# A change to a kernel

A Trainium2 kernel in raw Bass. Each change is traced through the code before it is run; then its result is given, and at the end why.

## The inputs

From the reference program:

~~~python
D_MODEL = 1024
BATCH = 1
SEQ = 512
DEPTH = 1
CTX_LEN = 256
GRID_W = 64
CHUNK = 64
EPS = 1e-6
GLA_HEADS = 4
GLA_DK = 64
GLA_DV = 128
GLA_INNER = GLA_HEADS * GLA_DV
GLA_RANK = 16
GLA_GATE_NORM = 16.0
SSD_HEADS = 8
SSD_P = 64
SSD_N = 64
SSD_GROUPS = 2
SSD_INNER = SSD_HEADS * SSD_P
SSD_CONV_DIM = SSD_INNER + 2 * SSD_GROUPS * SSD_N
CONV_K = 3
D_MIX = GLA_INNER + SSD_INNER
D_FF = -(-8 * D_MODEL // (3 * 256)) * 256
PROJ_SIZES = (GLA_HEADS * GLA_DK, GLA_HEADS * GLA_DK, GLA_INNER, GLA_INNER, 2 * GLA_RANK,
              SSD_INNER, SSD_CONV_DIM, 2 * SSD_HEADS)
D_IN_PROJ = sum(PROJ_SIZES)
PROJ_SPLITS = tuple(int(s) for s in np.cumsum(PROJ_SIZES)[:-1])
DEPTH_2 = 2
N_BRANCH = 4
BRANCH_WIDTH = 256
HEAD_DIM = 64
N_HEADS = BRANCH_WIDTH // HEAD_DIM
MLA_Q_RANK = 256
MLA_KV_RANK = 128
MLA_NOPE_DIM = 64
MLA_ROPE_DIM = 32
MLA_V_DIM = BRANCH_WIDTH // N_HEADS
ROPE_BASE = 10000.0
CONV_CH = BRANCH_WIDTH
CONV_WIDTH = 31
FORGET_BIAS_INIT = 3.0
TOP_K = 2
def setup_inputs(seed=0):
    out = dict(first_inputs(seed))
    for name, value in second_inputs(seed + 1).items():
        if name != "x":
            out[name + "_2"] = value
    return out
def setup_inputs(seed=0):
    import zlib
    import numpy as np
    out = dict(_drawn_inputs(seed))
    spreads = {}
    factors = {'conv_b': 4.02,
     'gla_bg_f': 2.769,
     'gla_bg_b': 2.969,
     'b_gate_2': 8.0,
     'b_forget_2': 56.232,
     'mla_q_norm_2': 8.0,
     'mla_kv_norm_2': 8.0,
     'conv_b_2': 6.546,
     'conv_ln_g_2': 7.291,
     'conv_ln_b_2': 8.0,
     'b_router_group_2': 4.623,
     'b_router_expert_2': 6.121}
    for name, (base, spread) in spreads.items():
        noise = np.random.default_rng([zlib.crc32(name.encode()), seed]).standard_normal(out[name].shape)
        drawn = base * np.exp(spread * noise) if base else spread * noise
        out[name] = jnp.asarray(drawn.astype(out[name].dtype))
    for name, factor in factors.items():
        out[name] = (out[name] * factor).astype(out[name].dtype)
    return out
~~~

## The kernel

This version passes the check below. Parts that the changes do not touch are left out, as marked.

~~~python
from contextlib import ExitStack, contextmanager
import numpy as np
import concourse.bass as bass
from concourse import mybir
F32 = mybir.dt.float32
F32R = mybir.dt.float32r
I32 = mybir.dt.int32
U32 = mybir.dt.uint32
ALU = mybir.AluOpType
ACT = mybir.ActivationFunctionType
AX = mybir.AxisListType
P = 128
D = 1024
KD = D // P
LAT, CTX = 512, 256
LT, CT = LAT // P, CTX // P
# ... lines 17 to 32 left out
H2 = 4
MD = 96
RD = 16
ARENA = 25000
CW = 31
# ... lines 38 to 53 left out
def build(nc, t):
    with ExitStack() as ctx:
# ... lines 56 to 61 left out
        def S(name):
            table = ring_sems if name in RING else layer_sems if inside["now"] else block_sems
            if name not in table:
                spare = [s for n, s in block_sems.items() if n not in taken] if table is layer_sems else []
                if spare:
                    n = next(n for n in block_sems if n not in taken)
                    taken.add(n)
                    table[name] = block_sems[n]
                else:
                    table[name] = ctx.enter_context(nc.semaphore(name if table is not layer_sems else "layer_" + name))
            return table[name]
# ... lines 73 to 83 left out
        ps = ctx.enter_context(nc.psum_tensor("banks", [P, 8, HB], F32))
# ... lines 85 to 93 left out
        ident_r = sb("ident", [P, P], F32R)
        ident = ident_r[:, :].bitcast(F32)
# ... lines 96 to 101 left out
        causal_r = sb("causal", [P, P], F32R)
# ... lines 103 to 107 left out
        stat = sb("stat", [P, 64])
# ... lines 109 to 124 left out
        def rendezvous(eng, name):
            passed[name] = passed.get(name, 0) + 1
            eng.drain().then_inc(S("stage_done"), 1)
            eng.wait_ge(S("stage_done"), 4 * passed[name])
# ... lines 129 to 143 left out
        def mm3(out, terms, start, stop):
            terms = list(terms)
            for i, (lh, ll, rh, rl) in enumerate(terms):
                nc.tensor.matmul(out, lh, rh, start=start and i == 0, stop=False)
                nc.tensor.matmul(out, lh, rl, start=False, stop=False)
                last = nc.tensor.matmul(out, ll, rh, start=False, stop=stop and i == len(terms) - 1)
            return last
# ... lines 151 to 168 left out
        def parts_hi(act, name, hi, src):
            for h, x in zip(hi, src):
                nc.scalar.activation(h, x, ACT.Copy).then_inc(S(name + "_hi"), 1)
        def parts_lo(dve, name, hi, src, lo, at=0):
            for i, (h, x, l) in enumerate(zip(hi, src, lo)):
                dve.wait_ge(S(name + "_hi"), at + i + 1)
                nc.vector.tensor_tensor(l, x, h.bitcast(F32), ALU.subtract).then_inc(S(name + "_lo"), 1)
# ... lines 176 to 188 left out
        def A(at, *shape):
            return cut(at, *shape)[0]
# ... lines 191 to 269 left out
        hT_lat = [hT[:, k, 0:LAT] for k in range(KD)]
# ... lines 271 to 276 left out
        def consts_pool(pool):
            g = nc.gpsimd
            ident, causal = A(24000, P), A(24128, P)
# ... lines 280 to 467 left out
        def modulated(chunk):
            def write(k, t0, w, src):
                r = 48 if t0 >= LT else 0
                return nc.scalar.activation(hT[:, k, t0 * P:t0 * P + w], src, ACT.Identity,
                                            scale=cols[:, r + 8 * (chunk + 1) + k:r + 8 * (chunk + 1) + k + 1],
                                            bias=cols[:, r + 8 * chunk + k:r + 8 * chunk + k + 1])
# ... lines 474 to 479 left out
        tok_of = lambda i: slice(i * P, (i + 1) * P)
# ... lines 481 to 659 left out
        def proj_dve(dve):
            V = nc.vector
            def conv_step(n):
# ... lines 663 to 675 left out
                else:
# ... lines 677 to 683 left out
                    done = dve.drain()
# ... lines 685 to 979 left out
        def merge_act(act):
            A_ = nc.scalar.activation
            def rooted(i):
# ... lines 983 to 989 left out
                A_(mstat[:, 28 + 6 * i:30 + 6 * i], mstat[:, 6 * i + 4:6 * i + 6], ACT.Sqrt, bias=eps_a[:, :], scale=1.0 / 256).then_inc(S("merge_rms"), 1)
# ... lines 991 to 997 left out
        def o_turned(act, i):
            for b in range(2):
                act.wait_ge(S("o_turn_acc"), 2 * i + b + 1)
                nc.scalar.activation(hT[:, 4 * b:4 * b + 4, tok_of(i)], ps[:, 2 * i + b, :].rearrange("p (k n) -> p k n", n=P), ACT.Copy).then_inc(S("o_turn_free"), 1)
# ... lines 1002 to 1006 left out
        def out_pe(pe):
            def turned(i):
                pe.wait_ge(S("merged"), i + 1)
                for k in range(KD):
                    last = nc.tensor.transpose(ps[:, 2 * i + k // 4, (k % 4) * P:(k % 4 + 1) * P], o_mix[:, i, k * P:(k + 1) * P], ident[:, :])
                    if k % 4 == 3:
                        last.then_inc(S("o_turn_acc"), 1)
            def product(i):
                pe.wait_ge(S("o_turn_free"), 2 * i + 2)
                for j in range(2):
                    if i == 0:
                        landed(pe, N_OUT + j, 0)
                    mm(ps[:, 2 * i + j, :], [(hT[:, k, tok_of(i)], slot(N_OUT + j)[:, k, :]) for k in range(KD)]).then_inc(S("mix_acc"), 1)
# ... lines 1020 to 1025 left out
            pe.sem_inc(S("unit_used"), 2)
# ... lines 1027 to 1045 left out
        def post_root(act, name, i):
            nc.scalar.activation(stat[:, 40 + i:41 + i], stat[:, 36 + i:37 + i], ACT.Identity, bias=eps_a[:, :], scale=1.0 / D)
            act.drain()
            nc.scalar.activation(stat[:, 8 + i:9 + i], stat[:, 32 + i:33 + i], ACT.Sqrt, bias=stat[:, 40 + i:41 + i], scale=1.0 / D).then_inc(S(name + "_rms"), 1)
# ... lines 1050 to 1058 left out
        def out_act(act):
            def modulated_tile(i):
                for k in range(KD):
                    if k % 4 == 0:
                        act.wait_ge(S("ffn_turn_acc"), 2 * i + k // 4 + 1)
                    last = nc.scalar.activation(hT[:, k, tok_of(i)], ps[:, 2 * i + k // 4, (k % 4) * P:(k % 4 + 1) * P], ACT.Identity,
                                                scale=cols[:, 32 + k:33 + k], bias=cols[:, 24 + k:25 + k])
                    if k % 4 == 3:
                        last.then_inc(S("ffn_turn_free"), 1)
            for i in range(LT):
# ... lines 1069 to 1077 left out
                nc.scalar.activation(stat[:, 20 + i:21 + i], stat[:, i:i + 1], ACT.Sqrt, bias=eps_a[:, :], scale=1.0 / D).then_inc(S("ffn_rms"), 1)
# ... lines 1079 to 1083 left out
        def out_dve(dve):
            V = nc.vector
            def hat(i):
# ... lines 1087 to 1089 left out
                V.tensor_scalar(xf_hat[:, i, :], x_res[:, i, :], stat[:, 24 + i:25 + i], None, ALU.mult).then_inc(S("ffn_hat"), 1)
            def parts(i):
                for b in range(2):
# ... lines 1093 to 1096 left out
                    V.tensor_tensor(hT_r[:, at, tok_of(i)], hT[:, at, tok_of(i)], up_x_all[:, at, tok_of(i)].bitcast(F32), ALU.subtract).then_inc(S("up_x_lo"), 1)
# ... lines 1098 to 1116 left out
        def up_pe(pe):
            pe.wait_ge(S("up_x_lo"), 2 * LT)
            for it, u in rounds(pe, UP, SLOTS):
                n, r = up_chunk(it, u)
                for q in range(4):
# ... lines 1122 to 1132 left out
                    if q < 3:
                        last.then_inc(S("unit_used"), 1)
                pe.drain().then_inc(S("unit_used"), 1)
# ... lines 1136 to 1172 left out
        def down_pe(pe):
            for k in range(FT):
# ... lines 1175 to 1182 left out
                if k < FT - 1:
                    last.then_inc(S("unit_used"), 1)
# ... lines 1185 to 1197 left out
        def down_act(act):
            for k in range(FT):
                act.wait_ge(S("unit_used"), U_DN + k + 1)
# ... lines 1201 to 1214 left out
        yT = A(0, 4, 2, LAT)
        ln_row = A(4096, 2, D)
# ... lines 1217 to 1230 stand in the diff
        s_v = A(9216, LT, H2, P)
        f_q = A(11264, H2, LAT)
        f_k = A(13312, 2, LAT)
        f_v = A(14336, LT, H2, P)
        hp = A(16384, 2, LAT + CW - 1)
        c_acc = A(5120, 2, LAT)
        c_sig = A(18492, 2, LAT)
        c_sq = c_sig
# ... lines 1239 to 1244 left out
        F_LOW = 32
        F_ROWS = F_LOW + H2
        f_row = A_r(17468, LAT)
        f_pick = A_r(4608, H2, P)
        fox_p = A(16384, 2, LAT)
        fox_pt = [A(6144, LT, LAT), A(8192, LT, LAT)]
        px_hi = [A_r(1024 + LAT * k, LAT) for k in range(4)] + [A_r(19516 + LAT * k, LAT) for k in range(4)]
        px_lo = [A_r(3072 + LAT * k, LAT) for k in range(2)] + [A_r(20540 + LAT * k, LAT) for k in range(2, KD)]
# ... lines 1253 to 1351 left out
        def yb_open_pool(pool):
            for c in range(2):
                nc.gpsimd.dma_start(y_rows[2 * LAT:2 * LAT + 1, 0:P], ident[0:1, :]).then_inc(S(f"yb_out{c}"), 16)
# ... lines 1355 to 1362 left out
        def rope_pe(pe):
            pe.wait_ge(S("pos_float"), 1)
            nc.tensor.transpose(ps[:, 6, 0:LT], pos_f[:, :], ident[0:LT, 0:LT]).then_inc(S("pos_acc"), 1)
# ... lines 1366 to 1392 left out
        def layer_const_act(act, lay, j):
# ... lines 1394 to 1398 left out
            else:
                act.dma_start(f_bias[:, :], at_layer("b_forget_2", lay).broadcast_to([P, H2])).then_inc(S("rows_in"), 16)
# ... lines 1401 to 1411 left out
        def mla_pe(pe, R):
            def z0_tile(i):
                if i >= 2:
                    pe.wait_ge(S("z0_hat"), i - 1)
                mm(ps[:, 4 + i % 2, 0:420], [(hT[:, k, tok_of(i)], slot(N_Z0)[:, k, 0:420]) for k in range(KD)]).then_inc(S("z0_acc"), 1)
# ... lines 1417 to 1423 left out
            def uq_tile(i):
# ... lines 1425 to 1427 left out
                mm(ps[:, 2, 0:384], [(cq_t[:, k, tok_of(i)], slot(N_UQ)[:, k, 0:384]) for k in range(2)]).then_inc(S("uq_acc"), 1)
                mm(ps[:, 3, :], [(ckv_t[:, tok_of(i)], slot(N_UQ)[:, 2, :])]).then_inc(S("uq_acc"), 1)
# ... lines 1430 to 1442 left out
            pe.sem_inc(S("unit_used"), 2)
# ... lines 1444 to 1446 left out
            nc.tensor.transpose(ps[:, 7, 0:103], rows_tmp[0:103, :], ident[0:103, 0:103]).then_inc(S("c2_acc"), 1)
# ... lines 1448 to 1460 left out
            qk_turned(1)
            uq_tile(3)
# ... lines 1463 to 1475 stand in the diff
            def latent(i):
                act.wait_ge(S("z0_turn_acc"), i + 1)
                for k in range(3):
                    dst = (cq_t[:, k, :] if k < 2 else ckv_t)[:, tok_of(i)]
                    last = A_(dst, ps[:, i % 2, k * P:(k + 1) * P], ACT.Identity, scale=c2[:, k:k + 1])
                last.then_inc(S("z0_turn_free"), 1)
            def heads_out(i):
                act.wait_ge(S("uq_acc"), 2 * i + 1)
                A_(q_raw[:, i, :, :], ps[:, 2, 0:384].rearrange("p (h d) -> p h d", h=H2), ACT.Copy).then_inc(S("uq_out"), 1)
                act.wait_ge(S("uq_acc"), 2 * i + 2)
                kv = ps[:, 3, :].rearrange("p (h d) -> p h d", h=H2)
                A_(k_raw[:, i, :, 0:64], kv[:, :, 0:64], ACT.Copy)
                for e in range(2):
                    last = A_(v_mla[:, i, e::2, 64 * e:64 * (e + 1)], kv[:, e::2, 64:128], ACT.Copy)
                last.then_inc(S("uq_out"), 1)
            def q_turned(i):
                act.wait_ge(S("mqk_acc"), 2 * i + 1)
# ... lines 1493 to 1500 stand in the diff
            act.wait_ge(S("v_zero"), 1)
            heads_out(0)
# ... lines 1503 to 1508 left out
            latent(3)
            heads_out(2)
# ... lines 1511 to 1520 stand in the diff
                V.reciprocal(stat[:, 16 + 2 * i:18 + 2 * i], stat[:, 8 + 2 * i:10 + 2 * i])
                dve.drain()
                z = ps[:, 4 + i % 2, :]
                V.tensor_scalar(z0[:, i, 0:256], z[:, 0:256], stat[:, 16 + 2 * i:17 + 2 * i], None, ALU.mult)
                V.tensor_scalar(z0[:, i, 256:384], z[:, 256:384], stat[:, 17 + 2 * i:18 + 2 * i], None, ALU.mult).then_inc(S("z0_hat"), 1)
            def k_rope(i):
                cos, sin = rope[:, 0, i, :], rope[:, 1, i, :]
                k1, k2 = z0[:, i, 384:400], z0[:, i, 400:416]
                t = [k_tmp[:, i, j, :] for j in range(4)]
# ... lines 1530 to 1532 left out
                t = [x[:, None, :].to_broadcast([P, H2, RD]) for x in t]
                V.tensor_tensor(k_raw[:, i, :, 64:80], t[0], t[1], ALU.subtract)
                V.tensor_tensor(k_raw[:, i, :, 80:96], t[2], t[3], ALU.add)
            def q_rope(i):
                dve.wait_ge(S("uq_out"), 2 * i + 1)
                cos, sin = (rope[:, j, i, None, :].to_broadcast([P, H2, RD]) for j in range(2))
                q1, q2 = q_raw[:, i, :, 64:80], q_raw[:, i, :, 80:96]
# ... lines 1540 to 1544 left out
                V.tensor_tensor(q2, t[2], t[3], ALU.add)
                dve.drain().then_inc(S("roped"), 1)
            def k_turned(i):
# ... lines 1548 to 1559 stand in the diff
            z0_scaled(3)
            k_rope(3)
            k_turned(0)
            q_rope(1)
            dve.wait_ge(S("rows_in"), 8 * 16)
            V.tensor_tensor(f_log[:, :, :], z0[:, :, 416:420], f_bias[:, None, :].to_broadcast([P, LT, H2]), ALU.add).then_inc(S("f_biased"), 1)
            q_rope(2)
# ... lines 1567 to 1572 stand in the diff
            act.wait_ge(S("f_biased"), 1)
            A_(f_tmp[:, :, :], f_log[:, :, :], ACT.Abs)
            act.drain()
            A_(f_tmp[:, :, :], f_tmp[:, :, :], ACT.Exp, scale=-1.0)
            act.drain()
            A_(stat[:, 32:48], f_tmp[:, :, :].rearrange("p a b -> p (a b)"), ACT.Ln, bias=one_c[:, :]).then_inc(S("f_ln"), 1)
        def forget_dve(dve):
            V = nc.vector
            dve.wait_ge(S("f_ln"), 1)
            ft = f_tmp[:, :, :].rearrange("p a b -> p (a b)")
            fl = f_log[:, :, :].rearrange("p a b -> p (a b)")
            u, v = stat[:, 48:64], stat[:, 16:32]
            V.tensor_scalar(u, ft, 1.0, None, ALU.add)
            V.tensor_tensor(v, ft, ft, ALU.mult)
            dve.drain()
            V.tensor_scalar(u, u, -1.0, 1e-30, ALU.add, ALU.max)
            V.tensor_tensor(v, ft, v, ALU.subtract)
            dve.drain()
            V.reciprocal(u, u)
            dve.drain()
            V.tensor_tensor(u, u, ft, ALU.mult)
            dve.drain()
            V.tensor_tensor(u, u, stat[:, 32:48], ALU.mult)
            dve.drain()
            V.tensor_tensor(u, u, v, ALU.max)
            dve.drain()
            V.scalar_tensor_tensor(fl, fl, 0.0, u, ALU.min, ALU.subtract)
        UNITS = H2 * LT
        def soft_pe(pe, nm, q, k, v, p, pt, row=None):
            def scores(u):
                h, i = divmod(u, LT)
                w = (i + 1) * P
                if u >= 2:
                    pe.wait_ge(S(nm + "_exp"), u - 1)
                out = ps[:, u % 2, 0:w]
                nc.tensor.matmul(out, q(h, i), k(h, w), start=True, stop=False)
                if row is not None:
                    nc.tensor.matmul(out, f_pick[0:F_ROWS, h, :], row[0:F_ROWS, 0:w], start=False, stop=False)
                nc.tensor.matmul(ps[:, u % 2, w - P:w], ident_r[:, :], causal_r[:, :], start=False, stop=True).then_inc(S(nm + "_acc"), 1)
            def values(h):
                pe.wait_ge(S(nm + "_ptc"), LT * (h + 1))
                for j in range(LT):
                    last = nc.tensor.matmul(ps[:, 4 + h // 2, j * P:LAT], v[:, j, h, :], pt[h % 2][:, j, j * P:LAT],
                                            start=(h % 2 == 0 and j == 0), stop=(h % 2 == 1 and j == LT - 1))
                last.then_inc(S(nm + "_pv"), 1)
            scores(0)
            for u in range(UNITS + 1):
                if u + 1 < UNITS:
                    scores(u + 1)
                if not u:
                    continue
                n = u - 1
                h, i = divmod(n, LT)
                if n >= 2:
                    pe.wait_ge(S(nm + "_ptc"), n - 1)
                pe.wait_ge(S(nm + "_pn"), n + 1)
                for j in range(i + 1):
                    last = nc.tensor.transpose(ps[:, 2 + n % 2, j * P:(j + 1) * P], p[:, n % 2, j * P:(j + 1) * P], ident[:, :])
                last.then_inc(S(nm + "_tr"), 1)
                if i == 1 and h:
                    values(h - 1)
            values(H2 - 1)
        def soft_act(act, nm, p, pt, scale, branch, joint):
            def turned(u):
                h, i = divmod(u, LT)
                act.wait_ge(S(nm + "_tr"), u + 1)
                if h >= 2:
                    act.wait_ge(S(nm + "_pv"), h - 1)
                nc.scalar.activation(pt[h % 2][:, 0:i + 1, tok_of(i)], ps[:, 2 + u % 2, 0:(i + 1) * P].rearrange("p (a b) -> p a b", b=P),
                                     ACT.Copy).then_inc(S(nm + "_ptc"), 1)
            for u in range(UNITS + 2):
                if u < UNITS:
                    w = (u % LT + 1) * P
                    act.wait_ge(S(nm + "_max"), u + 1)
                    if u >= 2:
                        act.wait_ge(S(nm + "_tr"), u - 1)
                    c = u % 2
                    nc.scalar.activation(p[:, c, 0:w], ps[:, c, 0:w], ACT.Exp, scale=scale, bias=stat[:, c:c + 1],
# ... lines 1651 to 1658 stand in the diff
                nc.scalar.activation(yT[:, branch, r, :], ps[:, 4 + r, :], ACT.Copy)
        def soft_dve(dve, nm, p, scale, joint):
            V = nc.vector
            for u in range(UNITS + 1):
                c = u % 2
                if u < UNITS:
                    dve.wait_ge(S(nm + "_acc"), u + 1)
                    V.tensor_reduce(stat[:, 4 + c:5 + c], ps[:, c, 0:(u % LT + 1) * P], AX.X, ALU.max)
                    dve.drain()
                    V.tensor_scalar(stat[:, c:c + 1], stat[:, 4 + c:5 + c], -scale, None, ALU.mult).then_inc(S(nm + "_max"), 1)
                if u:
                    w, c = ((u - 1) % LT + 1) * P, 1 - c
                    dve.wait_ge(S(nm + "_exp"), u)
                    V.reciprocal(stat[:, 6 + c:7 + c], stat[:, 2 + c:3 + c])
# ... lines 1673 to 1685 stand in the diff
            split_hi(act, N_GT, 0, R, (U_GT, 0))
        def gate_first_dve(dve):
# ... lines 1688 to 1693 stand in the diff
                    if c == 0:
# ... lines 1695 to 1712 stand in the diff
            for q in range(1, 4):
                split(c, q)
            if c < last:
                split(c + 1, 0)
        def pj_split_act(act, R):
            return lambda c, q: split_hi(act, N_CV + c, q, R, (4 * c + q, q))
        def pj_split_dve(dve):
            return lambda c, q: split_lo(dve, N_CV + c, q, (4 * c + q, q))
# ... lines 1721 to 1737 stand in the diff
                            A_(q[r, 2 * j + e, :], ps[r, b, :], ACT.Copy, scale=0.125)
# ... lines 1739 to 1784 stand in the diff
                for k in range(2):
                    col = c2[:, 35 + 2 * w + k:36 + 2 * w + k]
                    if w == 0:
                        V.tensor_scalar(c_acc[:, k, :], hp[:, k, 0:LAT], col, c2[:, 97 + k:98 + k], ALU.mult, ALU.add)
                    else:
# ... lines 1790 to 1799 stand in the diff
            nc.gpsimd.tensor_copy(f_pick[F_LOW:F_ROWS, :, :], ident[F_LOW:F_ROWS, F_LOW:F_ROWS, None].to_broadcast([H2, H2, P]))
            pool.drain().then_inc(S("pj_zero"), 1)
# ... lines 1802 to 1815 left out
        def conv_root_act(act):
# ... lines 1817 to 1819 left out
            nc.scalar.activation(c_rs, c_rs, ACT.Exp, scale=-0.5).then_inc(S("cv_std"), 1)
        def conv_hat_dve(dve):
            dve.wait_ge(S("cv_std"), 1)
            nc.vector.tensor_tensor(c_acc, c_acc, c_rs[:, None, :].to_broadcast([P, 2, LAT]), ALU.mult).then_inc(S("glu_hat"), 1)
        def conv_silu_act(act):
            act.wait_ge(S("glu_hat"), 1)
            for k in range(2):
                nc.scalar.activation(yT[:, 2, k, :], c_acc[:, k, :], ACT.Silu, scale=c2[:, 99 + k:100 + k],
                                     bias=c2[:, 101 + k:102 + k])
# ... lines 1829 to 1833 left out
        def fsum_act(act):
            act.wait_ge(S("fsum_acc"), 1)
            nc.scalar.activation(f_row[0:H2, :], ps[0:H2, SMALL_BANK, :], ACT.Copy, scale=-1.0).then_inc(S("f_row_out"), 1)
        def fsum_dve(dve):
            dve.wait_ge(S("f_row_out"), 1)
            nc.vector.scalar_tensor_tensor(f_row[F_LOW:F_ROWS, :], ps[0:H2, SMALL_BANK, :], -1.0, f_row[0:H2, :].bitcast(F32), ALU.mult, ALU.subtract).then_inc(S("f_row_out"), 1)
# ... lines 1840 to 1847 left out
        def sb_pe(pe):
# ... lines 1849 to 1873 left out
            def values(s):
                r, k, q0 = sb_step(s)
                pe.wait_ge(S("sb_exp"), s + 1)
                if s == LT:
                    pe.wait_ge(S("cv_std"), 1)
                for e in range(2):
                    cuts = [(0, P), (P, LAT - q0)] if e == 0 and k < LT - 1 else [(0, LAT - q0)]
                    for a, b in cuts:
                        last = nc.tensor.matmul(ps[:, 4 + r, q0 + a:q0 + b], s_v[:, k, 2 * r + e, :], sb_a[:, s % 2, e, q0 + a:q0 + b],
                                                start=(e == 0 and k == LT - 1), stop=(e == 1 and k == 0))
                last.then_inc(S("sb_pv"), 1)
# ... lines 1885 to 1887 left out
            for s in range(SB_STEPS):
                stays(s)
                if s + 2 < SB_STEPS:
# ... lines 1891 to 1899 stand in the diff
            A_ = nc.scalar.activation
            nc.scalar.preload_act_table_set(EXP_LN)
            for s in range(SB_STEPS + 1):
                if s < SB_STEPS:
# ... lines 1904 to 1910 left out
                    A_(tt, tt, ACT.Exp, scale=-1.0)
                    act.drain()
                    A_(tt, tt, ACT.Ln, bias=one_c[:, :]).then_inc(S("sb_ln"), 1)
                if s:
                    r, k, q0 = sb_step(s - 1)
                    a = sb_a[:, (s - 1) % 2, :, q0:LAT]
                    act.wait_ge(S("sb_log"), s)
# ... lines 1918 to 1924 stand in the diff
                    A_(yT[:, 1, 0, :], ps[:, 4, :], ACT.Copy)
            act.wait_ge(S("sb_pv"), SB_STEPS)
            A_(yT[:, 1, 1, :], ps[:, 5, :], ACT.Copy)
        def sb_dve(dve):
            V = nc.vector
            for s in range(SB_STEPS):
# ... lines 1931 to 1944 left out
                    V.tensor_tensor(sb_later[0][:, :, 0:P], sb_sp[1][:, :, P:2 * P], sb_sp[2][:, :, 0:P], ALU.add)
                    V.tensor_tensor(sb_later[0][:, :, P:2 * P], sb_sp[1][:, :, 2 * P:3 * P], sb_later[1], ALU.add).then_inc(S("sb_later"), 1)
# ... lines 1947 to 1957 stand in the diff
            for j in range(8):
                n, c0 = N_GT + j, 2468 + j * HB
# ... lines 1960 to 1964 left out
        def gate_pe(pe, R):
            for j in range(8):
                br, half = divmod(j, 2)
                n = N_GT + j
                for q in range(4):
# ... lines 1970 to 1984 left out
                    if q < 3:
                        last.then_inc(S("unit_used"), 1)
                pe.drain().then_inc(S("unit_used"), 1)
                pe.drain().then_inc(S("chunk_free"), 1)
            pe.wait_ge(S("gt_free"), 32)
            for q in range(4):
# ... lines 1991 to 1997 left out
                if q < 3:
                    last.then_inc(S("unit_used"), 1)
# ... lines 2000 to 2031 left out
        def gate_act(act, lay, R):
            def split(c, q):
                split_hi(act, N_GT + c, q, R, (U_GT + 4 * c + q, q))
# ... lines 2035 to 2044 left out
            def branch_parts(j):
                if j == 0:
                    act.wait_ge(S("wbr_in"), 4 * 16)
                if j % 2 == 0:
                    nc.scalar.activation(yb_hi, yT[:, j // 2, :, :], ACT.Copy).then_inc(S("br_hi"), 1)
                nc.scalar.activation(wb_hi, wb_cols(w_br, j), ACT.Copy).then_inc(S("br_hi"), 1)
            for j in range(8):
# ... lines 2052 to 2054 left out
                for d in range(4):
# ... lines 2056 to 2060 left out
                    nc.scalar.activation(gate_s[:, g % 2, :], ps[:, d, :], ACT.Sigmoid, bias=c2[:, col:col + 1]).then_inc(S("gt_sig"), 1)
# ... lines 2062 to 2069 left out
        def gate_dve(dve):
            V = nc.vector
            def split(c, q):
                split_lo(dve, N_GT + c, q, (U_GT + 4 * c + q, q))
# ... lines 2074 to 2079 left out
            def branch_parts(j):
                if j % 2 == 0:
                    dve.wait_ge(S("br_hi"), branch_at(j))
                    V.tensor_tensor(yT_lo[:, j // 2, :, :], yT[:, j // 2, :, :], yb_hi.bitcast(F32), ALU.subtract).then_inc(S("br_lo"), 1)
# ... lines 2084 to 2118 left out
        def ln2_act(act):
            def turned(i):
                act.dma_start(t["out"][0][tok_of(i), :], x_res[:, i, :]).then_inc(S("out_done"), 16)
                x_turn_act(act, "x_turn", i, 4 + 2 * (i % 2))
            for i in range(LT):
                act.wait_ge(S("ln2_var"), i + 1)
                nc.scalar.activation(stat[:, i:i + 1], mv[:, i, 1:2], ACT.Sqrt, bias=eps_b[:, :]).then_inc(S("ln2_std"), 1)
# ... lines 2126 to 2137 left out
        def ln_tile(dve, which, i):
# ... lines 2139 to 2146 left out
            V.scalar_tensor_tensor(x, x, stat[:, 8 + i:9 + i], ln_row[:, 1, :], ALU.mult, ALU.add).then_inc(S(which + "_rows"), 1)
# ... lines 2148 to 2152 left out
        def route_act(act, lay):
            A_ = nc.scalar.activation
            def shifted(i):
                act.wait_ge(S("lg_tok"), i + 1)
                A_(lgT[0:36, tok_of(i)], ps[0:36, 6 + i % 2, 0:P], ACT.Identity, bias=b_rt[0:36, 0:1]).then_inc(S("lg_bias"), 1)
            act.wait_ge(S("wrt_in"), 4 * 16)
            for i in range(LT):
                act.wait_ge(S("ln1_var"), i + 1)
                A_(stat[:, i:i + 1], mv[:, i, 1:2], ACT.Sqrt, bias=eps_b[:, :]).then_inc(S("ln1_std"), 1)
# ... lines 2162 to 2164 left out
                A_(hT[:, :, tok_of(i)], ps[:, 2 * (i % 2):2 * (i % 2) + 2, :].rearrange("p a (b n) -> p (a b) n", n=P), ACT.Copy).then_inc(S("m_copied"), 1)
# ... lines 2166 to 2170 left out
            A_(gex, gex, ACT.Exp).then_inc(S("lg_exp"), 1)
            act.wait_ge(S("e_diff"), 1)
            A_(e_w[:, 1, :], e_w[:, 1, :], ACT.Exp).then_inc(S("e_exp"), 1)
        def route_pe(pe):
# ... lines 2175 to 2182 left out
            def logits(i):
# ... lines 2184 to 2186 left out
                mm(ps[0:36, 6 + i % 2, 0:P], [(w_rt[:, k, :], hT[:, k, tok_of(i)]) for k in range(KD)]).then_inc(S("lg_tok"), 1)
# ... lines 2188 to 2741 left out
        def _(sp):
# ... lines 2743 to 2754 left out
        def _(pe):
# ... lines 2756 to 2774 left out
            with in_layer("pe"):
                for lay in layers("pe"):
# ... lines 2777 to 2784 stand in the diff
                    rendezvous(pe, "pe")
                    soft_pe(pe, "fox", lambda h, i: f_q[:, h, tok_of(i)], lambda h, w: f_k[:, h // 2, 0:w], f_v, fox_p, fox_pt, f_row)
# ... lines 2787 to 2794 left out
        def _(act):
# ... lines 2796 to 2815 left out
            set_back(act, "act", 0)
            act.sem_inc(S("out_done"), 1)
# ... lines 2818 to 2826 stand in the diff
                    sb_act(act)
                    rendezvous(act, "act")
                    soft_act(act, "fox", fox_p, fox_pt, 1.0, 3, lambda e: gate_first_act(e, R))
# ... lines 2830 to 2839 left out
        def _(dve):
# ... lines 2841 to 2860 left out
            set_back(dve, "dve", 0)
            with in_layer("dve"):
# ... lines 2863 to 2870 stand in the diff
                    rendezvous(dve, "dve")
                    soft_dve(dve, "fox", fox_p, 1.0, gate_first_dve)
# ... lines 2873 to 2881 left out
        def _(pool):
# ... lines 2883 to 2889 left out
            for _ in range(3):
# ... lines 2891 to 2895 left out
            for _ in range(2):
                rendezvous(pool, "pool")
# ... lines 2898 to 2905 stand in the diff
                    rendezvous(pool, "pool")
                    outside = [n for n in layer_sems if n.startswith(EARLY) or n.startswith(LATE)]
# ... lines 2908 to 2934 left out
~~~

## The check

Each version is built for the chip and then run in the instruction-level simulator with its race detector on. The run must end, and the outputs must be finite and agree with the reference within bounds. A version can fail by a data race, a semaphore race, a deadlock, NaN or inf, wrong values, a read of memory that it has not written, or a refusal by the build. The simulator fills memory that was never written with NaN and refuses most reads of bytes that still belong to an earlier tile.

## Change 1, to the kernel above

~~~diff
--- before.py
+++ after.py
@@ -1217,14 +1217,15 @@
         z0 = A(6144, LT, 420)
         cq_t = A(7824, 2, LAT)
         ckv_t = A(8848, LAT)
-        q_raw = A(9360, LT, H2, MD)
-        k_raw = A(10896, LT, H2, MD)
-        v_mla = A(12432, LT, H2, P)
-        mq_t = A(14480, H2, LAT)
-        mk_t = A(16528, H2, LAT)
-        rope_t = A(18576, 4, 256)
-        mla_p = A(19600, 2, LAT)
-        mla_pt = [A(20624, LT, LAT), A(22672, LT, LAT)]
+        q_raw = A(16384, LT, H2, MD)
+        k_raw = A(17920, LT, H2, MD)
+        v_mla = A(10240, LT, H2, P)
+        mq_t = A(12288, H2, LAT)
+        mk_t = A(14336, H2, LAT)
+        rope_t = A(4096, 4, 256)
+        mla_junk = A(5120, 2, LAT)
+        mla_p = A(6144, 2, LAT)
+        mla_pt = A(7168, LT, LAT)
         rows_tmp = A(24720, P)
         s_q = A(6144, H2, LAT)
         s_k = A(8192, 2, LAT)
@@ -1463,13 +1464,13 @@
             pe.drain().then_inc(S("chunk_free"), 1)
             qk_turned(2)
             qk_turned(3)
-        def mla_act(act, lay):
+        def mla_act(act, lay, R):
             A_ = nc.scalar.activation
             def z0_root(i):
                 act.wait_ge(S("z0_acc"), i + 1)
                 z = ps[:, 4 + i % 2, :]
-                A_(mla_p[:, 0, 0:256], z[:, 0:256], ACT.Square, scale=1.0 / 16, accum_out=stat[:, 2 * i:2 * i + 1])
-                A_(mla_p[:, 1, 0:128], z[:, 256:384], ACT.Square, scale=128 ** -0.5, accum_out=stat[:, 2 * i + 1:2 * i + 2])
+                A_(mla_junk[:, 0, 0:256], z[:, 0:256], ACT.Square, scale=1.0 / 16, accum_out=stat[:, 2 * i:2 * i + 1])
+                A_(mla_junk[:, 1, 0:128], z[:, 256:384], ACT.Square, scale=128 ** -0.5, accum_out=stat[:, 2 * i + 1:2 * i + 2])
                 A_(z0[:, i, 384:420], z[:, 384:420], ACT.Copy)
                 act.drain()
                 A_(stat[:, 8 + 2 * i:10 + 2 * i], stat[:, 2 * i:2 * i + 2], ACT.Sqrt, bias=eps_b[:, :]).then_inc(S("z0_rms"), 1)
@@ -1493,8 +1494,11 @@
                 A_(mq_t[0:MD, :, tok_of(i)], ps[0:MD, 6, :].rearrange("p (h n) -> p h n", n=P), ACT.Copy).then_inc(S("mqk_qfree"), 1)
             for j in range(len(const_rows) + 2):
                 layer_const_act(act, lay, j)
+            parts_hi(act, "px", px_hi[0:4], hT_lat[0:4])
             z0_root(0)
+            parts_hi(act, "px", px_hi[4:6], hT_lat[4:6])
             z0_root(1)
+            parts_hi(act, "px", px_hi[6:], hT_lat[6:])
             act.wait_ge(S("c2_full"), 1)
             latent(0)
             z0_root(2)
@@ -1511,10 +1515,11 @@
             q_turned(1)
             heads_out(3)
             q_turned(2)
+            pj_first_act(act, R)
             q_turned(3)
         def mla_dve(dve):
             V = nc.vector
-            k_tmp = mla_p[:, 1, 256:512].rearrange("p (i j n) -> p i j n", i=LT, j=4)
+            k_tmp = mla_junk[:, 1, 256:512].rearrange("p (i j n) -> p i j n", i=LT, j=4)
             q_tmp = rope_t.rearrange("p j (i h n) -> p i j h n", i=LT, h=H2)
             def z0_scaled(i):
                 dve.wait_ge(S("z0_rms"), i + 1)
@@ -1548,12 +1553,15 @@
                 dve.wait_ge(S("mqk_acc"), 2 * i + 2)
                 V.tensor_copy(mk_t[0:MD, :, tok_of(i)], ps[0:MD, 7, :].rearrange("p (h n) -> p h n", n=P)).then_inc(S("mqk_kfree"), 1)
             V.memset(v_mla, 0.0).then_inc(S("v_zero"), 1)
+            parts_lo(dve, "px", px_hi[0:4], hT_lat[0:4], px_lo[0:4])
             z0_scaled(0)
             k_rope(0)
             dve.wait_ge(S("c2_acc"), 1)
             V.tensor_copy(c2, ps[:, 7, 0:103]).then_inc(S("c2_full"), 1)
+            parts_lo(dve, "px", px_hi[4:6], hT_lat[4:6], px_lo[4:6], 4)
             z0_scaled(1)
             k_rope(1)
+            parts_lo(dve, "px", px_hi[6:], hT_lat[6:], px_lo[6:], 6)
             z0_scaled(2)
             k_rope(2)
             q_rope(0)
@@ -1567,6 +1575,7 @@
             k_turned(1)
             q_rope(3)
             k_turned(2)
+            pj_first_dve(dve)
             k_turned(3)
         def forget_act(act):
             A_ = nc.scalar.activation
@@ -1651,8 +1660,6 @@
                                          accum_out=stat[:, 2 + c:3 + c]).then_inc(S(nm + "_exp"), 1)
                 if u >= 2:
                     turned(u - 2)
-            if nm == "mla":
-                forget_act(act)
             joint(act)
             for r in range(2):
                 act.wait_ge(S(nm + "_pv"), 2 * r + 2)
@@ -1673,13 +1680,9 @@
                     dve.drain()
                     V.tensor_scalar(p[:, c, 0:w], p[:, c, 0:w], stat[:, 6 + c:7 + c], None, ALU.mult).then_inc(S(nm + "_pn"), 1)
             joint(dve)
-            if nm == "mla":
-                forget_dve(dve)
         def pj_first_act(act, R):
-            parts_hi(act, "px", px_hi[0:2], hT_lat[0:2])
             split_hi(act, N_CV, 0, R, (0, 0))
         def pj_first_dve(dve):
-            parts_lo(dve, "px", px_hi[0:2], hT_lat[0:2], px_lo[0:2])
             split_lo(dve, N_CV, 0, (0, 0))
         def gate_first_act(act, R):
             parts_hi(act, "gx", gx_hi[0:2], hT_lat[0:2])
@@ -1688,6 +1691,78 @@
             parts_lo(dve, "gx", gx_hi[0:2], hT_lat[0:2], hT_lo[0:2])
             split_lo(dve, N_GT, 0, (U_GT, 0))
         pj_jobs = ((N_CV, (2, 3, 0, 1)), (N_SB, (0, 1, 2, 3)), (N_VV, None), (N_FX, (0, 1, 2, 3)))
+        PJ_BANK = (0, 0, 4, 0)
+        SHARED = 8 * LT
+        SCORE_BANK, TURN_BANK, VALUE_BANK = 4, 6, 7
+        def soft_at(tile):
+            return [u for u in range(UNITS + 3) if 4 * u // 3 == tile]
+        def mla_step_pe(pe, u):
+            def scores(u):
+                h, i = divmod(u, LT)
+                w = (i + 1) * P
+                if u >= 2:
+                    pe.wait_ge(S("mla_exp"), u - 1)
+                out = ps[:, SCORE_BANK + u % 2, :]
+                nc.tensor.matmul(out[:, 0:w], mq_t[0:MD, h, tok_of(i)], mk_t[0:MD, h, 0:w], start=True, stop=False)
+                nc.tensor.matmul(out[:, w - P:w], ident_r[:, :], causal_r[:, :], start=False, stop=True).then_inc(S("mla_acc"), 1)
+            def turned(n):
+                if n:
+                    pe.wait_ge(S("mla_ptc"), n)
+                pe.wait_ge(S("mla_pn"), n + 1)
+                for j in range(n % LT + 1):
+                    last = nc.tensor.transpose(ps[:, TURN_BANK, j * P:(j + 1) * P], mla_p[:, n % 2, j * P:(j + 1) * P], ident[:, :])
+                last.then_inc(S("mla_tr"), 1)
+            def values(h):
+                pe.wait_ge(S("mla_ptc"), LT * (h + 1))
+                if h == 2:
+                    pe.wait_ge(S("mla_y"), 1)
+                for j in range(LT):
+                    last = nc.tensor.matmul(ps[:, VALUE_BANK, j * P:LAT], v_mla[:, j, h, :], mla_pt[:, j, j * P:LAT],
+                                            start=(h % 2 == 0 and j == 0), stop=(h % 2 == 1 and j == LT - 1))
+                last.then_inc(S("mla_pv"), 1)
+            if u == 0:
+                scores(0)
+            if u + 1 < UNITS:
+                scores(u + 1)
+            if LT < u < UNITS and u % LT == 1:
+                values(u // LT - 1)
+            if 1 <= u <= UNITS:
+                turned(u - 1)
+            if u == UNITS + 2:
+                values(H2 - 1)
+        def mla_step_act(act, u):
+            if u < UNITS:
+                w, c = (u % LT + 1) * P, u % 2
+                act.wait_ge(S("mla_max"), u + 1)
+                if u >= 2:
+                    act.wait_ge(S("mla_tr"), u - 1)
+                nc.scalar.activation(mla_p[:, c, 0:w], ps[:, SCORE_BANK + c, 0:w], ACT.Exp, scale=MD ** -0.5, bias=stat[:, c:c + 1],
+                                     accum_out=stat[:, 2 + c:3 + c]).then_inc(S("mla_exp"), 1)
+            if 2 <= u < UNITS + 2:
+                h, i = divmod(u - 2, LT)
+                act.wait_ge(S("mla_tr"), u - 1)
+                if h:
+                    act.wait_ge(S("mla_pv"), h)
+                nc.scalar.activation(mla_pt[:, 0:i + 1, tok_of(i)], ps[:, TURN_BANK, 0:(i + 1) * P].rearrange("p (a b) -> p a b", b=P),
+                                     ACT.Copy).then_inc(S("mla_ptc"), 1)
+            if u in (2 * LT + 2, UNITS + 2):
+                r = u // UNITS
+                act.wait_ge(S("mla_pv"), 2 * r + 2)
+                nc.scalar.activation(yT[:, 0, r, :], ps[:, VALUE_BANK, :], ACT.Copy).then_inc(S("mla_y"), 1)
+        def mla_step_dve(dve, u):
+            V = nc.vector
+            c = u % 2
+            if u < UNITS:
+                dve.wait_ge(S("mla_acc"), u + 1)
+                V.tensor_reduce(stat[:, 4 + c:5 + c], ps[:, SCORE_BANK + c, 0:(u % LT + 1) * P], AX.X, ALU.max)
+                dve.drain()
+                V.tensor_scalar(stat[:, c:c + 1], stat[:, 4 + c:5 + c], -MD ** -0.5, None, ALU.mult).then_inc(S("mla_max"), 1)
+            if 1 <= u <= UNITS:
+                w, c = ((u - 1) % LT + 1) * P, 1 - c
+                dve.wait_ge(S("mla_exp"), u)
+                V.reciprocal(stat[:, 6 + c:7 + c], stat[:, 2 + c:3 + c])
+                dve.drain()
+                V.tensor_scalar(mla_p[:, c, 0:w], mla_p[:, c, 0:w], stat[:, 6 + c:7 + c], None, ALU.mult).then_inc(S("mla_pn"), 1)
         def pj_pe(pe, R):
             for c, (n, tiles) in enumerate(pj_jobs):
                 for q in range(4):
@@ -1695,18 +1770,23 @@
                         pe.wait_ge(S("px_lo"), 2 * q + 2)
                     pe.wait_ge(S("unit_lo"), 4 * c + q + 1)
                     for m, j in enumerate(tiles or range(LT)):
-                        if q == 0 and c >= 2:
-                            pe.wait_ge(S("pj_free"), 4 * (c - 2) + m + 1)
+                        if q == 0 and c % 2:
+                            pe.wait_ge(S("pj_free"), 4 * (c // 2) + m + 1)
+                        if q == 0 and c == 2:
+                            pe.wait_ge(S("mla_y"), 2)
                         ks = (2 * q, 2 * q + 1)
                         if tiles:
                             terms = [(hi_cols(q, e, j * P, P), slot_lo(n)[:, k, j * P:(j + 1) * P], px_hi[k], px_lo[k]) for e, k in enumerate(ks)]
                         else:
                             terms = [(px_hi[k][:, tok_of(j)], px_lo[k][:, tok_of(j)], hi_cols(q, e, 0, HB), slot_lo(n)[:, k, :]) for e, k in enumerate(ks)]
-                        last = mm3(ps[:, 4 * (c % 2) + m, :], terms, q == 0, q == 3)
+                        last = mm3(ps[:, PJ_BANK[c] + m, :], terms, q == 0, q == 3)
                         if q == 3:
                             last.then_inc(S("pj_acc"), 1)
-                    if q < 3:
-                        last.then_inc(S("unit_used"), 1)
+                        elif m == 3:
+                            last.then_inc(S("unit_used"), 1)
+                        tile = 4 * LT * c + LT * q + m
+                        for u in soft_at(tile) if tile < SHARED else ():
+                            mla_step_pe(pe, u)
                 pe.drain().then_inc(S("unit_used"), 1)
                 pe.drain().then_inc(S("chunk_free"), 1)
         def unit_run(c, last, split):
@@ -1721,17 +1801,12 @@
         def pj_act(act, R):
             A_ = nc.scalar.activation
             split = pj_split_act(act, R)
-            parts_hi(act, "px", px_hi[2:], hT_lat[2:])
-            unit_run(0, 3, split)
-            act.wait_ge(S("pj_zero"), 1)
-            g = 0
             def done():
                 act.drain().then_inc(S("pj_free"), 1)
-            def qk_tiles(q, k):
-                nonlocal g
+            def qk_tiles(c, q, k):
                 for j in range(4):
-                    act.wait_ge(S("pj_acc"), g + 1)
-                    b = g % 8
+                    act.wait_ge(S("pj_acc"), 4 * c + j + 1)
+                    b = PJ_BANK[c] + j
                     if j < 2:
                         for e in range(2):
                             r = slice(64 * e, 64 * (e + 1))
@@ -1739,46 +1814,62 @@
                     else:
                         A_(k[:, j - 2, :], ps[:, b, :], ACT.Copy)
                     done()
-                    g += 1
-            for j in (2, 3, 0, 1):
-                act.wait_ge(S("pj_acc"), g + 1)
-                if j >= 2:
-                    A_(c_sig[:, j - 2, :], ps[:, g % 8, :], ACT.Sigmoid)
-                else:
-                    A_(hp[:, j, CW - 1:], ps[:, g % 8, :], ACT.Copy)
-                done()
-                g += 1
-            act.drain().then_inc(S("cv_in"), 1)
-            unit_run(1, 3, split)
-            qk_tiles(s_q, s_k)
+            for tile in range(SHARED):
+                if tile % LT == 0:
+                    split(*divmod(tile // LT + 1, 4))
+                for u in soft_at(tile):
+                    mla_step_act(act, u)
+                if tile == 14:
+                    for j in range(2):
+                        act.wait_ge(S("pj_acc"), j + 1)
+                        A_(c_sig[:, j, :], ps[:, j, :], ACT.Sigmoid)
+                        done()
+                if tile == 16:
+                    for j in range(2):
+                        act.wait_ge(S("pj_acc"), j + 3)
+                        A_(hp[:, j, CW - 1:], ps[:, 2 + j, :], ACT.Copy)
+                        done()
+                    act.drain().then_inc(S("cv_in"), 1)
+                if tile == 25:
+                    forget_act(act)
+            act.wait_ge(S("pj_zero"), 1)
+            qk_tiles(1, s_q, s_k)
             unit_run(2, 3, split)
             for i in range(LT):
-                act.wait_ge(S("pj_acc"), g + 1)
-                vv = ps[:, g % 8, :].rearrange("p (s h d) -> p s h d", s=2, h=H2)
+                act.wait_ge(S("pj_acc"), 8 + i + 1)
+                vv = ps[:, PJ_BANK[2] + i, :].rearrange("p (s h d) -> p s h d", s=2, h=H2)
                 for s, dst in enumerate((s_v, f_v)):
                     for e in range(2):
                         A_(dst[:, i, e::2, 64 * e:64 * (e + 1)], vv[:, s, e::2, :], ACT.Copy)
                 done()
-                g += 1
             unit_run(3, 3, split)
-            qk_tiles(f_q, f_k)
+            qk_tiles(3, f_q, f_k)
         def pj_dve(dve):
             split = pj_split_dve(dve)
             def split_and_tap(c, q):
                 split(c, q)
-                n = 4 * c + q - 5
-                conv_taps(dve, tap_at(n), tap_at(n + 1))
+                n = len(TAP_TILES) + 3 * (4 * c + q - 9)
+                conv_taps(dve, n, min(n + 3, CW - TAPS_SB))
             nc.vector.tensor_scalar(sb_mask, u_lt[:, :], -NEG, NEG, ALU.mult, ALU.add)
-            parts_lo(dve, "px", px_hi[2:], hT_lat[2:], px_lo[2:], 2)
-            unit_run(0, 3, split)
-            dve.wait_ge(S("pj_zero"), 1)
-            dve.wait_ge(S("cv_in"), 1)
-            nc.vector.tensor_tensor(hp[:, :, CW - 1:], hp[:, :, CW - 1:], c_sig, ALU.mult)
-            dve.drain()
-            for c in range(1, 4):
+            for tile in range(SHARED):
+                if tile % LT == 0:
+                    split(*divmod(tile // LT + 1, 4))
+                for u in soft_at(tile):
+                    mla_step_dve(dve, u)
+                if tile == 17:
+                    dve.wait_ge(S("cv_pad"), 1)
+                    dve.wait_ge(S("cv_in"), 1)
+                    nc.vector.tensor_tensor(hp[:, :, CW - 1:], hp[:, :, CW - 1:], c_sig, ALU.mult)
+                    dve.drain()
+                if tile in TAP_TILES:
+                    n = TAP_TILES.index(tile)
+                    conv_taps(dve, n, n + 1)
+                if tile == 26:
+                    forget_dve(dve)
+            for c in (2, 3):
                 unit_run(c, 3, split_and_tap)
-        def tap_at(n):
-            return 3 * n - max(0, n - 9)
+        TAP_TILES = (19, 21, 23, 25, 27, 29, 31)
+        TAPS_SB = 4
         def conv_taps(dve, a, b):
             V = nc.vector
             for w in range(a, min(b, CW)):
@@ -1790,10 +1881,11 @@
                         V.scalar_tensor_tensor(c_acc[:, k, :], hp[:, k, w:w + LAT], col, c_acc[:, k, :], ALU.mult, ALU.add)
                 dve.drain()
         def pj_pool(pool):
+            nc.gpsimd.memset(hp[:, :, 0:CW - 1], 0.0).then_inc(S("cv_pad"), 1)
+            nc.gpsimd.tensor_copy(f_pick[0:F_ROWS, :, :], ident[0:F_ROWS, 0:H2, None].to_broadcast([F_ROWS, H2, P]))
+            pool.wait_ge(S("mla_pv"), H2)
             for m in (s_q, s_v, f_q, f_v):
                 nc.gpsimd.memset(m, 0.0)
-            nc.gpsimd.memset(hp[:, :, 0:CW - 1], 0.0)
-            nc.gpsimd.tensor_copy(f_pick[0:F_ROWS, :, :], ident[0:F_ROWS, 0:H2, None].to_broadcast([F_ROWS, H2, P]))
             pool.drain()
             nc.gpsimd.tensor_copy(f_row[0:F_ROWS, :], s_q[0:F_ROWS, 0, :])
             pool.drain()
@@ -1891,9 +1983,9 @@
                     logits(s + 2)
                 if s:
                     values(s - 1)
-                if s == 1:
+                if s == 2:
                     conv_mean_pe(pe)
-                if s == 2:
+                if s == 3:
                     conv_var_pe(pe)
             values(SB_STEPS - 1)
         def sb_act(act):
@@ -1918,7 +2010,7 @@
                     A_(a, a, ACT.Exp).then_inc(S("sb_exp"), 1)
                 if s == 1:
                     fsum_act(act)
-                if s == 3:
+                if s == 4:
                     conv_root_act(act)
                 if s == LT + 1:
                     act.wait_ge(S("sb_pv"), LT)
@@ -1947,11 +2039,13 @@
                 dve.wait_ge(S("sb_own"), s + 1)
                 dve.wait_ge(S("sb_acc"), s + 1)
                 V.tensor_tensor(a, a, ps[:, 6:8, q0:LAT], ALU.add).then_inc(S("sb_log"), 1)
+                if s < 2:
+                    conv_taps(dve, CW - TAPS_SB + 2 * s, CW - TAPS_SB + 2 * s + 2)
                 if s == 1:
                     fsum_dve(dve)
-                if s == 2:
+                if s == 3:
                     conv_centre_dve(dve)
-                if s == 4:
+                if s == 5:
                     conv_hat_dve(dve)
         def gate_sp(sp, lay, R):
             w = at_layer("w_in_2", lay).rearrange("a (k p) n -> p (a k) n", p=P)
@@ -2777,8 +2871,6 @@
                     R = lay * LAYER_ROUNDS
                     mla_pe(pe, R)
                     rendezvous(pe, "pe")
-                    soft_pe(pe, "mla", lambda h, i: mq_t[0:MD, h, tok_of(i)], lambda h, w: mk_t[0:MD, h, 0:w], v_mla, mla_p, mla_pt)
-                    rendezvous(pe, "pe")
                     pj_pe(pe, R)
                     rendezvous(pe, "pe")
                     sb_pe(pe)
@@ -2818,9 +2910,7 @@
             with in_layer("act"):
                 for lay in layers("act"):
                     R = lay * LAYER_ROUNDS
-                    mla_act(act, lay)
-                    rendezvous(act, "act")
-                    soft_act(act, "mla", mla_p, mla_pt, MD ** -0.5, 0, lambda e: pj_first_act(e, R))
+                    mla_act(act, lay, R)
                     rendezvous(act, "act")
                     pj_act(act, R)
                     rendezvous(act, "act")
@@ -2863,8 +2953,6 @@
                 for lay in layers("dve"):
                     mla_dve(dve)
                     rendezvous(dve, "dve")
-                    soft_dve(dve, "mla", mla_p, MD ** -0.5, pj_first_dve)
-                    rendezvous(dve, "dve")
                     pj_dve(dve)
                     rendezvous(dve, "dve")
                     sb_dve(dve)
@@ -2898,8 +2986,7 @@
             set_back(pool, "pool", 0, [block_sems[n] for n in block_sems if n not in used])
             with in_layer("pool"):
                 for lay in layers("pool"):
-                    for _ in range(2):
-                        rendezvous(pool, "pool")
+                    rendezvous(pool, "pool")
                     pj_pool(pool)
                     for _ in range(2):
                         rendezvous(pool, "pool")
~~~

### Trace

1. Hunks in order.
 - Layout: `q_raw`, `k_raw`, `v_mla`, `mq_t`, `mk_t`, `rope_t`, `mla_p` move; `mla_junk` is new; `mla_pt` becomes one buffer.
 - `mla_act`/`mla_dve`: `px` parts and `pj_first_*` enter the MLA stage; squares and `k_tmp` go to `mla_junk`.
 - `soft_act`/`soft_dve`: the `forget_*` calls leave.
 - New `mla_step_*`: banks 4-7, `mla_y`.
 - `pj_pe`: `PJ_BANK`, changed waits, interleaved steps.
 - `pj_act`/`pj_dve`: a 32-tile loop, forget, conv input, taps.
 - `pj_pool`: `cv_pad`, `mla_pv` wait.
 - `sb_*`: last four taps, conv calls one step later.
 - Engine bodies: one stage and one rendezvous fewer.

2. Arena in the MLA stage, in words: px 1024-4096, `rope_t` 4096-5120, `mla_junk` 5120-6144, `z0` 6144-7824, `cq_t` to 8848, `ckv_t` to 9360, `v_mla` 10240-12288, `mq_t` to 14336, `mk_t` to 16384, `q_raw` to 17920, `k_raw` to 19456. The remaining px runs 19516-24636, and `rows_tmp` starts at 24720. No two overlap, and 25000 is not exceeded. `k_tmp` takes `mla_junk[:,1,256:512]`, clear of the square output 0:128.

3. Arena in the pj stage. `mla_p` 6144-7168 and `mla_pt` 7168-9216 cover `z0`, `cq_t`, `ckv_t`, all finished before the rendezvous. `s_q` to 8192, `s_v` 9216-11264, `f_q` 11264-13312 and `f_v` 14336-16384 cover live MLA operands. Can Pool zero them too early? `pool.wait_ge(S("mla_pv"), H2)` needs 4, set by `values(3)`, the last MLA matmuls on PE. The Trainium skill's TensorE page has matmuls start and complete in program order, so earlier reads of `mq_t`, `mk_t` and `mla_p` are done. ACT writes to all four after `pj_zero`; `f_k` follows in the same program. Closed.

4. `hp` 16384-17468 and `c_sig` 18492-19516 cover `q_raw`/`k_raw`, which die in stage one. The pad is memset with `cv_pad`, DVE waits for it, and the data waits on `cv_in` after an ACT drain. `f_row` 17468-17980 overlaps no live pj buffer. `f_pick` 4608-5120 and `c_acc` 5120-6144 follow `rope_t`/`mla_junk` across the rendezvous.

5. Early px. ACT issues parts 0-3, 4-5, 6-7; DVE waits `px_hi` with `at` 0, 4, 6, values 1 to 8. Could `parts_lo(..., 6)` block ACT? ACT issues parts 6-7 before `c2_full`; its `z0_root(1)` needs `z0_acc` 2, which PE's `if i >= 2` leaves free of DVE. No cycle. `pj_first_act` follows `q_turned(2)`, while PE's `chunk_free` precedes `qk_turned(2)`; DVE places its split after `k_turned(2)`. The bodies of the split helpers are left out.

6. Step schedule: tile is 4u//3. u=0 gives tile 0, u=1 gives 1, u=2 gives 2, u=3 gives 4, u=11 gives 14, u=12 gives 16, u=18 gives 24. PE step 0 issues scores 0 and 1. PE step u waits `mla_exp` u, then `mla_ptc` u-1 and `mla_pn` u. ACT step u produces ptc u-1 and waits `mla_max` u+1 and `mla_tr` u-1; DVE step u waits `mla_acc` u+1. Those PE products come from step u-1, so the rank falls every time.

7. Single `mla_pt`: is head 1 written over head 0? ACT u=6 waits `mla_pv` 1; `values(0)` runs in PE step 5, waiting `mla_ptc` 4 from ACT step 5. Middle: `values(2)` in step 13 waits ptc 12 and `mla_y` 1, which ACT sets at u=10 after `mla_pv` 2 from PE step 9. Last: ACT step 17 gives ptc 16, `values(3)` runs at step 18, then ACT u=18 has r = 1 and sets `mla_y` 2. Every step occurs once.

8. Banks. c=0 and c=1 use 0-3; MLA uses 4, 5, 6, 7. c=1 waits `pj_free` 1-4. ACT frees two at tile 14 after `pj_acc` 2 (PE tiles 12, 13), and two at tile 16 after PE tiles 14, 15. PE tile 14 needs step 11, which ACT issues before its `c_sig` wait; tile 15 has no step. PE tile 16 therefore finds its wait met. c=2 on banks 4-7 waits `mla_y` 2; ptc 16 and pn 16 were already seen on PE, covering turn and score readers. c=3 waits 5-8, from `qk_tiles(1,...)`. The PSUM page of the Trainium skill demands bank guarding among engines; each pair here has its semaphore.

9. Units. The loop splits 1 to 8 at tiles 0, 4, ..., 28, then `unit_run(2)` and `unit_run(3)` split 9 to 15. Split v meets PE in unit v-1 at the latest. `unit_used` still rises once for each q below 3, at m == 3, and once at the drain. `pj_acc` indices 4c+j+1 match.

10. Forget: ACT at tile 25, DVE at tile 26 after `f_ln`. It uses stat 16:64, while softmax uses stat 0:8. Its result is followed by the drain in the rendezvous.

11. Taps: 0-6 at the seven tiles; then n = 7, 10, 13, 16, 19, 22, 25, the last cut at 27. In sb, 27-28 at s=0 and 29-30 at s=1. All 31 run once, in order, each ending in a drain.

12. Does `conv_mean_pe` at s=2 read `c_acc` before taps 29-30? Those follow `sb_log` 2, so `values(1)` alone would not order them. PE first issues `stays(2)`. The sb inputs for step 2 come through DVE iteration 2, behind the tap drains, if `stays` waits on that; its lines are left out, and the shift from s=1 to s=2 agrees with it. Later calls: centre DVE 3, var PE 3, root ACT 4, hat DVE 5; `values(4)` runs in PE iteration 5 and its `cv_std` comes from ACT 4. No cycle.

13. `hp` now lives into sb. Whether a hidden sb buffer lies at 16384-17468 cannot be told; printed buffers do not.

14. Rendezvous: PE, ACT, DVE and Pool each lose exactly one, so counts of 4 still match. `tap_at` and the argument `g` have no printed remaining use. New operands are ACT/DVE on PSUM and Pool on SBUF, legal.

15. Forecast: no fault on printed lines. The riskiest access is the `c_acc` read by `conv_mean_pe`, closed by the later placement `if s == 2` after `stays(s)`, with the tap drains; residual risk sits in the hidden sb lines. A pass is expected.

Verdict before the run: it passes the check (chance of passing: 74 in 100).

### Result

The version passed the check. It also gave the right result on a Trainium2 chip.

## Why change 1 passed

A near version failed with a data race:

~~~text
RaceCondition: Single-core race (core 0)
WRITE(arena) without proper synchronization with prior op READ(arena) which is PE instruction #3590, but this WRITE is only synchronized with PE instructions through #3577.
Prior Instruction I-4331 :  PE Matmult wait:S[pre_hat]>=16 out=[dt.float32@banks_set+3584:[[4096, 128], [1, 512]]] in=[dt.float32@arena_set+7168:[[25000, 128], [1, 512]], dt.float32@arena_set+10624:[[25000, 128], [1, 128]]] start_tensor_calc=False stop_tensor_calc=False tile_size=(128, 128) tile_position=(0, 0) 
Current Instruction I-16457 :  PL Memset wait:S[pre_turn_acc]>=4 out=[dt.float32@arena_set+6144:[[25000, 128], [1, 2048]]] mode=Const constant=0 
~~~

From that version to this one:

~~~diff
--- before.py
+++ after.py
@@ -1725,5 +1725,5 @@
             if u + 1 < UNITS:
                 scores(u + 1)
-            if u > LT and u % LT == 1:
+            if LT < u < UNITS and u % LT == 1:
                 values(u // LT - 1)
             if 1 <= u <= UNITS:
~~~

The narrowest place is Pool's release over live MLA operands. `pool.wait_ge(S("mla_pv"), H2)` waits for 4, then `s_q` at words 6144-8192 is zeroed over `mla_p` and the start of `mla_pt` (7168).

The line that keeps this right is `if LT < u < UNITS and u % LT == 1`. With UNITS = 16 it calls `values` at u = 5, 9 and 13; `if u == UNITS + 2` adds `values(3)` at u = 18. So the fourth increment comes from the last MLA matmul.

In the near version `u > LT and u % LT == 1` also holds at u = 17, giving `values(3)` there and again at 18. The first brings `mla_pv` to 4 and releases Pool; the second still reads. The message fits: bank offset 3584 is bank 7, 10624 = 10240 + 3·128 is `v_mla` for j = 0, h = 3, and 7168 is `mla_pt`, inside the memset's 6144 + 2048. PE is covered to #3577; tiles 23 and 24 issue 12 matmuls, so #3590 is the second call's first, if only matmuls count. The printed semaphore name differs, likely because `S` reuses block semaphores.

The rule, that a count frees memory only if no read follows the increment that reaches the awaited value, comes from code and message.

The trace in hindsight. The forecast was right. Steps 3 and 7 decided it: step 3 ties Pool's wait for 4 to `values(3)` as the last MLA matmuls, and step 7 places that call at step 18 only. Neither tried u = 17 against `LT < u < UNITS`, the bound the near version lacked, though the counts they give are correct. There is a slip of wording in step 14: `g` was a local counter in `pj_act`, not an argument. Steps 5 and 9 rest on left-out split helpers, step 10 on unseen `f_tmp` and `f_log` places, step 12 on left-out `stays` and `conv_mean_pe`, step 13 on unseen sb buffers. The simulator pass settles those doubts for the simulated run. The chip run was also right, though that alone does not exclude a rare race.

To carry over. When a count releases memory to another engine in an unrolled schedule that runs past its last unit, list every trip on which the counting call fires, tail trips included, and check that none reads after the count is reached.
